# A change to a kernel

A Trainium2 kernel in Tile. Each change is traced through the code before it is run; then its result is given, and at the end why.

## The inputs

From the reference program:

~~~python
D_MODEL = 2048
BATCH = 1
SEQ = 256
DEPTH = 2
HEAD_DIM = 128
ROPE_DIM = HEAD_DIM // 4
ROPE_THETA = 500000.0
A_Q_HEADS = 16
A_KV_HEADS = 4
IDX_HEADS = 16
IDX_DIM = 64
IDX_ROPE_DIM = IDX_DIM // 4
TOPK_MAX = 256
B_GROUPS = ((128, 1), (512, 4), (2048, 16))
B_Q_HEADS = 16
B_KV_HEADS = 4
D_FF = 4 * D_MODEL
Q_BLOCK = 128
EPS = 1e-6
N_A = DEPTH // 2
N_B = DEPTH - N_A
A_Q_W = A_Q_HEADS * HEAD_DIM
A_KV_W = A_KV_HEADS * HEAD_DIM
A_QI_W = IDX_HEADS * IDX_DIM
A_IN_W = A_Q_W + 2 * A_KV_W + A_QI_W + IDX_DIM + IDX_HEADS
A_SPLITS = (A_Q_W, A_Q_W + A_KV_W, A_Q_W + 2 * A_KV_W, A_Q_W + 2 * A_KV_W + A_QI_W,
            A_Q_W + 2 * A_KV_W + A_QI_W + IDX_DIM)
B_Q_W = len(B_GROUPS) * B_Q_HEADS * HEAD_DIM
B_KV_W = B_KV_HEADS * HEAD_DIM
B_OUT_W = B_Q_HEADS * HEAD_DIM
kernel_name = "yoco_dsa_dilated_hybrid"
_drawn_inputs = setup_inputs
def setup_inputs(seed: int = 0) -> dict:
    key = jax.random.key(seed)
    ks = jax.random.split(key, 13)
    def w(k, shape):
        return jax.random.normal(k, shape, jnp.float32) * (shape[-2] ** -0.5)
    def gain(k, shape):
        return 1.0 + 0.01 * jax.random.normal(k, shape, jnp.float32)
    return {
        'x': jax.random.normal(ks[0], (BATCH, SEQ, D_MODEL), jnp.float32),
        'a_attn_norm': gain(ks[1], (N_A, D_MODEL)),
        'a_w_in': w(ks[2], (N_A, D_MODEL, A_IN_W)),
        'a_w_out': w(ks[3], (N_A, A_Q_W, D_MODEL)),
        'kv_norm': gain(ks[4], (D_MODEL,)),
        'w_kv': w(ks[5], (D_MODEL, 2 * B_KV_W)),
        'b_attn_norm': gain(ks[6], (N_B, D_MODEL)),
        'b_w_q': w(ks[7], (N_B, D_MODEL, B_Q_W)),
        'b_w_out': w(ks[8], (N_B, B_OUT_W, D_MODEL)),
        'mlp_norm': gain(ks[9], (DEPTH, D_MODEL)),
        'w_up': w(ks[10], (DEPTH, D_MODEL, D_FF)),
        'w_down': w(ks[11], (DEPTH, D_FF, D_MODEL)),
        'final_norm': gain(ks[12], (D_MODEL,)),
    }
def setup_inputs(seed=0):
    import zlib
    import numpy as np
    out = dict(_drawn_inputs(seed))
    spreads = {}
    factors = {'kv_norm': 24.421, 'b_attn_norm': 27.425, 'mlp_norm': 4.87, 'final_norm': 34.055}
    for name, (base, spread) in spreads.items():
        noise = np.random.default_rng([zlib.crc32(name.encode()), seed]).standard_normal(out[name].shape)
        drawn = base * np.exp(spread * noise) if base else spread * noise
        out[name] = __import__('jax').numpy.asarray(drawn.astype(out[name].dtype))
    for name, factor in factors.items():
        out[name] = (out[name] * factor).astype(out[name].dtype)
    return out
~~~

## The kernel

This version passes the check below.

~~~python
from collections import deque
from contextlib import ExitStack
import numpy as np
import concourse.bass as bass
import concourse.tile as tile
from concourse import mybir
from concourse.masks import make_identity
from concourse._compat import with_exitstack
F32 = mybir.dt.float32
F32R = mybir.dt.float32r
AF = mybir.ActivationFunctionType
ALU = mybir.AluOpType
AX = mybir.AxisListType
P = 128
SEQ = 256
NT = SEQ // P
D = 2048
KC = D // P
HD = 128
NH = 16
NKV = 4
REP = NH // NKV
IH = 16
ID = 64
TOPK = 64
DFF = 4 * D
EPS = 1e-6
SCALE = HD ** -0.5
WI_SCALE = (IH ** -0.5) * (ID ** -0.5)
B_GROUPS = ((128, 1), (512, 4), (2048, 16))
NG = len(B_GROUPS)
ROPE_THETA = 500000.0
RH = HD // 4
RI = ID // 4
BIG = 1e30
TAKEN = -3e38
HALF = 512
GW = 1024
SPREAD_A = (15, 14)
SPREAD_B = 15
CUT_A = 8
CUT_B = 14
Q_W = NH * HD
KV_W = NKV * HD
QI_W = IH * ID
COL_K = Q_W
COL_QI = Q_W + 2 * KV_W
COL_KI = COL_QI + QI_W
NSM = ID + IH
def shape_constants():
    out = []
    for rot in (RH, RI):
        inv = np.float32(ROPE_THETA) ** (-np.arange(0, rot, 2, dtype=np.float32) / np.float32(rot))
        ang = np.arange(SEQ, dtype=np.float32)[:, None] * inv[None, :].astype(np.float32)
        c, s = np.cos(ang), np.sin(ang)
        out += [np.concatenate([c, c], 1), np.concatenate([-s, s], 1)]
    rope = np.concatenate(out, 1).astype(np.float32)
    rope = np.ascontiguousarray(rope.reshape(NT, P, -1).transpose(1, 0, 2))
    t = np.arange(SEQ)
    causal = t[None, :] <= t[:, None]
    cm = np.where(causal, 0.0, BIG).astype(np.float32)
    cm = np.ascontiguousarray(cm.reshape(NT, P, SEQ).transpose(1, 0, 2))
    ms = []
    for b in range(NT):
        q, k = t[b * P:(b + 1) * P, None], t[None, :(b + 1) * P]
        for win, dil in B_GROUPS:
            d = q - k
            ok = (d >= 0) & (d % dil == 0) & (d // dil <= win // dil)
            ms.append(np.where(ok, 0.0, BIG))
    mb = np.ascontiguousarray(np.concatenate(ms, 1).astype(np.float32))
    return rope, cm, mb
@with_exitstack
def yoco_kernel(ctx: ExitStack, tc: tile.TileContext, x, a_norm, a_w_in, a_w_out, kv_norm, w_kv,
                b_norm, b_w_q, b_w_out, mlp_norm, w_up, w_down, final_norm, c_rope, c_causal, c_maskb, out):
    nc = tc.nc
    x2, out2 = x[0], out[0]
    const = ctx.enter_context(tc.tile_pool(name="const", bufs=1))
    hpool = ctx.enter_context(tc.tile_pool(name="hpool", bufs=1))
    xtp = ctx.enter_context(tc.tile_pool(name="xtp", bufs=8))
    wp = ctx.enter_context(tc.tile_pool(name="wp", bufs=3))
    keep = ctx.enter_context(tc.tile_pool(name="keep", bufs=1))
    wk = ctx.enter_context(tc.tile_pool(name="wk", bufs=2))
    ps = ctx.enter_context(tc.tile_pool(name="ps", bufs=6, space=bass.MemoryType.PSUM))
    ps2 = ctx.enter_context(tc.tile_pool(name="ps2", bufs=2, space=bass.MemoryType.PSUM))
    def b4(dt=F32):
        return wk.tile([P, 1024], dt, name="b4" + ("r" if dt == F32R else ""), tag="b4", bufs=4)
    def b3(dt=F32):
        return wk.tile([P, 768], dt, name="b3" + ("r" if dt == F32R else ""), tag="b3", bufs=4)
    def b2(dt=F32):
        return wk.tile([P, 512], dt, name="b2" + ("r" if dt == F32R else ""), tag="b2", bufs=10)
    def b1(dt=F32):
        return wk.tile([P, 256], dt, name="b1", tag="b1", bufs=3)
    def small(n, name):
        return wk.tile([P, n], F32, name=name, tag="small", bufs=12)
    def side():
        return ps2.tile([P, HALF], F32, name="side")
    h = [[hpool.tile([P, HALF], F32, name=f"h{t}_{s}") for s in range(4)] for t in range(NT)]
    def load_x(s):
        for t in range(NT):
            nc.sync.dma_start(h[t][s], x2[t * P:(t + 1) * P, s * HALF:(s + 1) * HALF])
    load_x(0)
    ident = const.tile([P, P], F32, name="ident")
    make_identity(nc, ident)
    rope_c = const.tile([P, NT, 2 * RH + 2 * RI], F32, name="rope_c")
    graw = b1()[:5 * KC, :P]
    gT = const.tile([P, 5 * KC], F32, name="gT")
    gains = [a_norm[0], mlp_norm[0], kv_norm, b_norm[0], mlp_norm[1]]
    for i, g in enumerate(gains):
        nc.scalar.dma_start(graw[i * KC:(i + 1) * KC, :], g.rearrange("(k p) -> k p", p=P))
    G_A, G_M0, G_KV, G_B, G_M1 = range(5)
    gps = side()
    nc.tensor.transpose(gps[:, :5 * KC], graw, ident[:5 * KC, :5 * KC])
    nc.vector.tensor_copy(gT, gps[:, :5 * KC])
    queue = deque()
    spread = [0]
    def enqueue(units, over):
        lists = [[g] * n for g, n in units]
        for i in range(max(len(l) for l in lists)):
            queue.extend(l[i] for l in lists if i < len(l))
        spread[0] = over
    def pump():
        n = -(-len(queue) // max(1, spread[0]))
        spread[0] -= 1
        for _ in range(n):
            next(queue.popleft(), None)
    def flush():
        while queue:
            next(queue.popleft(), None)
    def rope(v, heads, half, tok, idx):
        off = 2 * RH if idx else 0
        w = 2 * half
        cc = rope_c[:, tok, off:off + w].unsqueeze(1).to_broadcast([P, heads, w])
        sn = rope_c[:, tok, off + w:off + w + half].unsqueeze(1).to_broadcast([P, heads, half])
        sp = rope_c[:, tok, off + w + half:off + 2 * w].unsqueeze(1).to_broadcast([P, heads, half])
        t = wk.tile([P, 2, heads, w], F32, name="rt", tag="rt", bufs=2)
        nc.vector.tensor_tensor(t[:, 0], v[:, :, :w], cc, op=ALU.mult)
        nc.vector.tensor_tensor(t[:, 1, :, :half], v[:, :, half:w], sn, op=ALU.mult)
        nc.vector.tensor_tensor(t[:, 1, :, half:], v[:, :, :half], sp, op=ALU.mult)
        nc.vector.tensor_tensor(v[:, :, :w], t[:, 0], t[:, 1], op=ALU.add)
    def split(hi, lo, src):
        nc.scalar.copy(hi, src)
        nc.vector.tensor_tensor(lo, src, hi.bitcast(F32), op=ALU.subtract)
    def mm3(o, a_hi, a_lo, b_hi, b_lo, start, stop):
        nc.tensor.matmul(o, a_hi, b_hi, start=start, stop=False)
        nc.tensor.matmul(o, a_hi, b_lo, start=False, stop=False)
        nc.tensor.matmul(o, a_lo, b_hi, start=False, stop=stop)
    def scaled(dst, src, scale, on_act):
        if on_act:
            nc.scalar.activation(dst, src, AF.Copy, scale=scale)
        else:
            nc.vector.tensor_scalar(dst, src, scale, None, op0=ALU.mult)
    def new_xt():
        return xtp.tile([P, 4, 2, SEQ], F32R, name="xt")
    def norm_transpose(c4, which):
        sets = [new_xt() for _ in which]
        for c2 in range(2):
            pt = side().rearrange("p (c t) -> p c t", c=2)
            for j in range(2):
                cc = 2 * c2 + j
                for t in range(NT):
                    nc.tensor.transpose(pt[:, j, t * P:(t + 1) * P], h[t][c4][:, cc * P:(cc + 1) * P], ident)
            for gi, xt in zip(which, sets):
                for j in range(2):
                    cc = 2 * c2 + j
                    g = gT[:, gi * KC + 4 * c4 + cc:gi * KC + 4 * c4 + cc + 1]
                    nc.scalar.activation(xt[:, cc, 0, :], pt[:, j, :], AF.Copy, scale=g)
                    nc.vector.scalar_tensor_tensor(xt[:, cc, 1, :], pt[:, j, :], g, xt[:, cc, 0, :].bitcast(F32),
                                                   op0=ALU.mult, op1=ALU.subtract)
        return sets
    class Stats:
        def __init__(self):
            self.ss = wk.tile([P, NT, 4], F32, name="ss", tag="ss", bufs=2)
        def add(self, t, s):
            nc.scalar.activation(b2(), h[t][s], AF.Square, accum_out=self.ss[:, t, s:s + 1])
        def mean(self):
            v = wk.tile([P, NT], F32, name="rv", tag="rv", bufs=2)
            nc.vector.tensor_reduce(v, self.ss, axis=AX.X, op=ALU.add)
            nc.vector.tensor_scalar(v, v, 1.0 / D, EPS, op0=ALU.mult, op1=ALU.add)
            return v
        def inv_square(self):
            y = wk.tile([P, NT], F32, name="ri", tag="ri", bufs=2)
            nc.vector.reciprocal(y, self.mean())
            return y
        def inv(self):
            v = self.mean()
            y, u = (wk.tile([P, NT], F32, name=n, tag=n, bufs=2) for n in ("ry", "ru"))
            nc.scalar.activation(u, v, AF.Sqrt)
            nc.vector.reciprocal(y, u)
            nc.vector.tensor_tensor(u, y, y, op=ALU.mult)
            nc.vector.tensor_tensor(u, u, v, op=ALU.mult)
            nc.vector.tensor_scalar(u, u, -0.5, 1.5, op0=ALU.mult, op1=ALU.add)
            nc.vector.tensor_tensor(y, y, u, op=ALU.mult)
            return y
    def stat_of(sets):
        return lambda k, hl, t: sets[k // 4][:, k % 4, hl, t * P:(t + 1) * P]
    def load_w(w, r0, nk, cols, width):
        n = len(cols) * width
        raw = wp.tile([P, 2, GW], F32, name="wraw", bufs=3).rearrange("p a b -> p (a b)")[:, :nk * n]
        raw = raw.rearrange("p (k c) -> p k c", k=nk)
        joined = all(c == cols[0] + i * width for i, c in enumerate(cols))
        for i, c in enumerate(cols[:1] if joined else cols):
            m = n if joined else width
            nc.sync.dma_start(raw[:, :, i * width:i * width + m],
                              w[r0:r0 + nk * P, c:c + m].rearrange("(k p) c -> p k c", p=P))
        return raw
    def gemm(stat, ks, w, row0, cols, evac, width=HALF, before=None):
        wd = len(cols) * width
        parts = [(a, min(a + HALF, wd)) for a in range(0, wd, HALF)]
        acc = [[ps.tile([P, HALF], F32, name="acc") for _ in parts] for _ in range(NT)]
        for k2 in range(ks[0], ks[-1], 2):
            raw = load_w(w, row0 + k2 * P, 2, cols, width)
            for k in (k2, k2 + 1):
                if before is not None:
                    before(k)
                hi = wp.tile([P, GW], F32R, name="whi")
                lo = wp.tile([P, GW], F32R, name="wlo")
                split(hi[:, :wd], lo[:, :wd], raw[:, k - k2])
                first, last = k == ks[0], k == ks[-1]
                for t in range(NT):
                    for a, b in ((0, hi), (0, lo), (1, hi)):
                        for i, (c0, c1) in enumerate(parts):
                            nc.tensor.matmul(acc[t][i][:, :c1 - c0], stat(k, a, t), b[:, c0:c1],
                                             start=first and a == 0 and b is hi, stop=last and a == 1)
                pump()
        for t in range(NT):
            for i, (c0, c1) in enumerate(parts):
                evac(t, i, acc[t][i][:, :c1 - c0])
    def gemm_small(stat, w, col, n, evac):
        per = 8
        raw = wp.tile([P, 2, GW], F32, name="wraw").rearrange("p a b -> p (a b)")[:, :KC * n].rearrange("p (k n) -> p k n", n=n)
        nc.sync.dma_start(raw, w[:, col:col + n].rearrange("(k p) c -> p k c", p=P))
        acc = [ps.tile([P, HALF], F32, name="acc") for _ in range(NT)]
        for k0 in range(0, KC, per):
            hi = wp.tile([P, GW], F32R, name="whi")[:, :per * n].rearrange("p (k n) -> p k n", n=n)
            lo = wp.tile([P, GW], F32R, name="wlo")[:, :per * n].rearrange("p (k n) -> p k n", n=n)
            split(hi, lo, raw[:, k0:k0 + per])
            for k in range(k0, k0 + per):
                for t in range(NT):
                    mm3(acc[t][:, :n], stat(k, 0, t), stat(k, 1, t), hi[:, k - k0, :], lo[:, k - k0, :], k == 0, k == KC - 1)
        for t in range(NT):
            evac(t, acc[t][:, :n])
    def transposed_split(dst, srcs):
        pt = side()
        for j, sr in enumerate(srcs):
            nc.tensor.transpose(pt[:, j * P:(j + 1) * P], sr, ident)
        p3 = pt[:, :len(srcs) * P].rearrange("p (j t) -> p j t", t=P)
        nc.scalar.copy(dst[:, 0], p3)
        nc.vector.tensor_tensor(dst[:, 1], p3, dst[:, 0].bitcast(F32), op=ALU.subtract)
    st = Stats()
    xa = []
    rA = []
    def arrive(k):
        if k % 4 == 0 and k // 4 + 1 < 4:
            c4 = k // 4 + 1
            load_x(c4)
            xa.extend(norm_transpose(c4, [G_A]))
        for t in range(NT):
            if k % 4 == 2 + t:
                st.add(t, k // 4)
        if k == KC - 1:
            rstd = st.inv()
            rk = wk.tile([P, NT], F32, name="rk", tag="rk", bufs=2)
            nc.vector.tensor_scalar(rk, rstd, -SCALE, None, op0=ALU.mult)
            rA.extend((rstd, rk))
    xa.extend(norm_transpose(0, [G_A]))
    stat = stat_of(xa)
    kiT = keep.tile([P, 2, SEQ], F32R, name="kiT")
    wi = [keep.tile([P, IH], F32, name=f"wi{t}") for t in range(NT)]
    maskA = keep.tile([P, NT, SEQ], F32, name="maskA", tag="layer_mask")
    qiT = [[None, None] for _ in range(NT)]
    kk_ps = []
    def evac_ki(t, acc):
        rstd = rA[0]
        kk = wk.tile([P, P], F32, name="kk", bufs=1)
        nc.scalar.activation(kk[:, :ID], acc[:, :ID], AF.Copy, scale=rstd[:, t:t + 1])
        nc.vector.tensor_scalar(wi[t], acc[:, ID:], rstd[:, t:t + 1], WI_SCALE, op0=ALU.mult, op1=ALU.mult)
        rope(kk[:, :ID].unsqueeze(1), 1, RI // 2, t, True)
        nc.vector.tensor_copy(kk[:, ID:], kk[:, :ID])
        if t == 0:
            kk_ps.append(side())
        nc.tensor.transpose(kk_ps[0][:, t * P:(t + 1) * P], kk, ident)
        if t == NT - 1:
            split(kiT[:, 0], kiT[:, 1], kk_ps[0][:, :SEQ])
    def index_queries(t, s, qi):
        rope(qi.rearrange("p (h d) -> p h d", d=ID), HALF // ID, RI // 2, t, True)
        yield
        q = b4(F32R).rearrange("p (a j t) -> p a j t", a=2, j=4)
        transposed_split(q, [qi[:, j * P:(j + 1) * P] for j in range(4)])
        qiT[t][s] = q
        yield
    def select(t):
        nk = (t + 1) * P
        per = HALF // nk
        isc = b2()[:, :nk]
        nc.vector.tensor_scalar(isc, cm[:, t, :nk], -1.0, None, op0=ALU.mult)
        for p0 in range(0, IH // 2, per):
            sp = [side(), side()]
            for j in range(per):
                for e in range(2):
                    q, pr = qiT[t][(p0 + j) // 4], (p0 + j) % 4
                    r = slice(e * ID, (e + 1) * ID)
                    mm3(sp[e][:, j * nk:(j + 1) * nk], q[r, 0, pr, :], q[r, 1, pr, :], kiT[r, 0, :nk], kiT[r, 1, :nk], True, True)
            for e in range(2):
                rl = b2()
                nc.scalar.activation(rl, sp[e], AF.Relu)
                for j in range(per):
                    hh = 2 * (p0 + j) + e
                    nc.vector.scalar_tensor_tensor(isc, rl[:, j * nk:(j + 1) * nk], wi[t][:, hh:hh + 1], isc,
                                                   op0=ALU.mult, op1=ALU.add)
            yield
        for i in range(TOPK // 8):
            m8 = small(8, "m8")
            nc.vector.max(out=m8, in_=isc)
            nc.vector.match_replace(out=isc, in_to_replace=m8, in_values=isc, imm_value=TAKEN)
            if i % 2 == 1:
                yield
        nc.vector.tensor_scalar(isc, isc, -2e38, BIG, op0=ALU.is_gt, op1=ALU.mult)
        nc.vector.tensor_tensor(maskA[:, t, :nk], isc, cm[:, t, :nk], op=ALU.add)
    def evac_qi(t, s, acc):
        qi = b2()
        scaled(qi, acc, rA[0][:, t:t + 1], s == 0)
        qis[t, s] = qi
    qis = {}
    gemm(stat, range(KC), a_w_in[0], 0, (COL_QI, COL_QI + HALF), evac_qi, before=arrive)
    nc.scalar.dma_start(rope_c, c_rope)
    cm = b2().rearrange("p (t k) -> p t k", t=NT)
    nc.scalar.dma_start(cm, c_causal)
    gemm_small(stat, a_w_in[0], COL_KI, NSM, evac_ki)
    def index_all():
        for t in range(NT):
            for s in range(2):
                yield from index_queries(t, s, qis[t, s])
        yield from select(0)
        yield from select(1)
    n_index = 4 * 2 + (2 + 4) + (4 + 4) + 1
    enqueue([(index_all(), n_index)], 20)
    kT = keep.tile([P, 2, NKV, SEQ], F32R, name="kT")
    vv = [keep.tile([P, 2, KV_W], F32R, name=f"vv{t}") for t in range(NT)]
    rkv = []
    def evac_kv(t, s, acc):
        rstd, rk = rkv
        if s == 0:
            kS = b2()
            nc.scalar.activation(kS, acc, AF.Copy, scale=rk[:, t:t + 1])
            rope(kS.rearrange("p (h d) -> p h d", d=HD), NKV, RH // 2, t, False)
            transposed_split(kT[:, :, :, t * P:(t + 1) * P], [kS[:, j * P:(j + 1) * P] for j in range(4)])
        else:
            nc.scalar.activation(vv[t][:, 0], acc, AF.Copy, scale=rstd[:, t:t + 1])
            nc.vector.scalar_tensor_tensor(vv[t][:, 1], acc, rstd[:, t:t + 1], vv[t][:, 0].bitcast(F32),
                                           op0=ALU.mult, op1=ALU.subtract)
    rkv[:] = rA
    gemm(stat, range(KC), a_w_in[0], 0, (COL_K, COL_K + KV_W), evac_kv)
    def values(kvh, t, n, probs, oT):
        pTs = []
        for kb in range(t + 1):
            pT = (b4 if n == 4 else b2)(F32R).rearrange("p (a j t) -> p a j t", a=2, j=n)
            transposed_split(pT, [probs(r, kb) for r in range(n)])
            pTs.append(pT)
            yield
        po = side()[:, :n * P]
        for kb in range(t + 1):
            v = vv[kb][:, :, kvh * HD:(kvh + 1) * HD]
            mm3(po, v[:, 0], v[:, 1], pTs[kb][:, 0].rearrange("p j t -> p (j t)"),
                pTs[kb][:, 1].rearrange("p j t -> p (j t)"), kb == 0, kb == t)
        p3 = po.rearrange("p (j t) -> p j t", j=n)
        o = oT[:, :, :, t * P:(t + 1) * P]
        nc.scalar.copy(o[:, :, 0, :], p3)
        nc.vector.tensor_tensor(o[:, :, 1, :], p3, o[:, :, 0, :].bitcast(F32), op=ALU.subtract)
        yield
    def attend_a(kvh, t, qs, oT):
        rope(qs.rearrange("p (h d) -> p h d", d=HD), REP, RH // 2, t, False)
        yield
        q = b4(F32R).rearrange("p (a j t) -> p a j t", a=2, j=4)
        transposed_split(q, [qs[:, j * P:(j + 1) * P] for j in range(4)])
        yield
        nk = (t + 1) * P
        per = HALF // nk
        nm, den, rd = small(REP, "nm"), small(REP, "den"), small(REP, "rd")
        e = b4()
        for r0 in range(0, REP, per):
            sp = side()
            for r in range(r0, r0 + per):
                o = sp[:, (r - r0) * nk:(r - r0 + 1) * nk]
                mm3(o, q[:, 0, r, :], q[:, 1, r, :], kT[:, 0, kvh, :nk], kT[:, 1, kvh, :nk], True, True)
            for r in range(r0, r0 + per):
                o = sp[:, (r - r0) * nk:(r - r0 + 1) * nk]
                er = e[:, r * nk:(r + 1) * nk]
                nc.vector.tensor_tensor_reduce(er, o, maskA[:, t, :nk], 1.0, 3e38, ALU.add, ALU.min, nm[:, r:r + 1])
                nc.scalar.activation(er, er, AF.Exp, bias=nm[:, r:r + 1], scale=-1.0, accum_out=den[:, r:r + 1])
            yield
        nc.vector.reciprocal(rd, den)
        for r in range(REP):
            er = e[:, r * nk:(r + 1) * nk]
            nc.vector.tensor_scalar(er, er, rd[:, r:r + 1], None, op0=ALU.mult)
        yield
        yield from values(kvh, t, REP, lambda r, kb: e[:, r * nk + kb * P:r * nk + (kb + 1) * P], oT)
    def steps_a(t):
        return 2 + (t + 1) + 1 + (t + 1) + 1
    oTs = []
    for pair in range(2):
        got = {}
        def evac_qa(t, s, acc):
            got[s, t] = b2()
            scaled(got[s, t], acc, rA[0][:, t:t + 1], s == 0)
        gemm(stat, range(KC), a_w_in[0], 0, (pair * GW, pair * GW + HALF), evac_qa)
        flush()
        for s in range(2):
            oTs.append(new_xt())
            enqueue([(attend_a(2 * pair + s, t, got[s, t], oTs[-1]), steps_a(t)) for t in range(NT)], SPREAD_A[pair])
    def residual(stats, n, scale=None):
        def evac(t, s, acc):
            hh = h[t][2 * n + s]
            if scale is None:
                nc.vector.tensor_tensor(hh, acc, hh, op=ALU.add)
            else:
                nc.vector.scalar_tensor_tensor(hh, acc, scale()[:, t:t + 1], hh, op0=ALU.mult, op1=ALU.add)
            if stats is not None:
                stats.add(t, 2 * n + s)
        return evac
    def project(oTs, w, gains_next, cut):
        st = Stats()
        sets = [[] for _ in gains_next]
        stat = stat_of(oTs)
        for n in range(2):
            gemm(stat, range(cut), w, 0, (n * GW, n * GW + HALF), residual(None, n))
        flush()
        for n in range(2):
            gemm(stat, range(cut, KC), w, 0, (n * GW, n * GW + HALF), residual(st, n))
            for c4 in (2 * n, 2 * n + 1):
                for i, xt in enumerate(norm_transpose(c4, gains_next)):
                    sets[i].append(xt)
        return st, sets
    st, (xm,) = project(oTs, a_w_out[0], [G_M0], CUT_A)
    NE = DFF // GW
    def mlp(i, xm, st_in, gains_next):
        us = {}
        r2 = st_in.inv_square()
        def up(f):
            acc = [ps.tile([P, HALF], F32, name="acc") for _ in range(4)]
            for k4 in range(0, KC, 4):
                raw = load_w(w_up[i], k4 * P, 4, (f * HALF,), HALF)
                for k2 in range(k4, k4 + 4, 2):
                    hi = wp.tile([P, GW], F32R, name="whi").rearrange("p (k c) -> p k c", k=2)
                    lo = wp.tile([P, GW], F32R, name="wlo").rearrange("p (k c) -> p k c", k=2)
                    split(hi, lo, raw[:, k2 - k4:k2 - k4 + 2])
                    for k in range(k2, k2 + 2):
                        xk = xm[k // 4][:, k % 4]
                        for c in range(4):
                            cs = slice(c * P, (c + 1) * P)
                            def both():
                                nc.tensor.matmul(acc[c], hi[:, k - k2, cs], xk.rearrange("p a t -> p (a t)"),
                                                 start=k == 0, stop=k == KC - 1)
                            if k < KC - 1:
                                both()
                            nc.tensor.matmul(acc[c][:, :SEQ], lo[:, k - k2, cs], xk[:, 0], start=False, stop=False)
                            if k == KC - 1:
                                both()
            ut = new_xt()
            for c in range(4):
                s, q = b1(), b1()
                nc.scalar.copy(q, acc[c][:, SEQ:])
                nc.vector.tensor_tensor(s, acc[c][:, :SEQ], q, op=ALU.add)
                nc.vector.scalar_tensor_tensor(q, s, 0.0, s, op0=ALU.max, op1=ALU.mult)
                split(ut[:, c, 0], ut[:, c, 1], q)
            us[f] = ut
        st = Stats()
        sets = [[] for _ in gains_next]
        def down(e):
            last = e == NE - 1
            ustat = stat_of([us.pop(2 * e), us.pop(2 * e + 1)])
            for n in range(2):
                gemm(ustat, range(GW // P), w_down[i], e * GW, (n * GW, n * GW + HALF),
                     residual(st if last else None, n, lambda: r2))
                if last and gains_next:
                    for c4 in (2 * n, 2 * n + 1):
                        for j, xt in enumerate(norm_transpose(c4, gains_next)):
                            sets[j].append(xt)
        for e in range(NE):
            up(2 * e)
            up(2 * e + 1)
            if e:
                down(e - 1)
        down(NE - 1)
        return st, sets
    st, (xkv, xq) = mlp(0, xm, st, [G_KV, G_B])
    mb = keep.tile([P, NG * 3 * P], F32, name="mb", tag="layer_mask")
    nc.scalar.dma_start(mb, c_maskb)
    rB = st.inv()
    rkB = wk.tile([P, NT], F32, name="rk", tag="rk", bufs=2)
    nc.vector.tensor_scalar(rkB, rB, -SCALE, None, op0=ALU.mult)
    rkv[:] = [rB, rkB]
    gemm(stat_of(xkv), range(KC), w_kv, 0, (0, KV_W), evac_kv)
    PAIR = 2
    PW = PAIR * HD
    def attend_b(kvh, t, qs, oT):
        nk = (t + 1) * P
        m = mb[:, :NG * P] if t == 0 else mb[:, NG * P:]
        rope(qs.rearrange("p (h d) -> p h d", d=HD), NG * PAIR, RH // 2, t, False)
        yield
        pn = b2()
        for r in range(PAIR):
            nm = small(4, "nmb")
            e = b3()[:, :NG * nk]
            q = b3(F32R).rearrange("p (a g t) -> p a g t", a=2, g=NG)
            transposed_split(q, [qs[:, (g * PAIR + r) * HD:(g * PAIR + r + 1) * HD] for g in range(NG)])
            yield
            per = HALF // nk
            for g0 in range(0, NG, per):
                gs = range(g0, min(NG, g0 + per))
                sp = side()
                for g in gs:
                    mm3(sp[:, (g - g0) * nk:(g - g0 + 1) * nk], q[:, 0, g, :], q[:, 1, g, :],
                        kT[:, 0, kvh, :nk], kT[:, 1, kvh, :nk], True, True)
                w = len(gs) * nk
                init = 3e38 if g0 == 0 else nm[:, 0:1]
                dst = nm[:, 0:1] if g0 == 0 else nm[:, 1:2]
                nc.vector.tensor_tensor_reduce(e[:, g0 * nk:g0 * nk + w], sp[:, :w], m[:, g0 * nk:g0 * nk + w],
                                               1.0, init, ALU.add, ALU.min, dst)
                yield
            nc.scalar.activation(e, e, AF.Exp, bias=dst, scale=-1.0, accum_out=nm[:, 2:3])
            nc.vector.reciprocal(nm[:, 3:4], nm[:, 2:3])
            pr = pn[:, r * nk:(r + 1) * nk]
            nc.vector.tensor_tensor(pr, e[:, :nk], e[:, nk:2 * nk], op=ALU.add)
            nc.vector.tensor_tensor(pr, pr, e[:, 2 * nk:], op=ALU.add)
            nc.vector.tensor_scalar(pr, pr, nm[:, 3:4], None, op0=ALU.mult)
            yield
        yield from values(kvh, t, PAIR, lambda r, kb: pn[:, r * nk + kb * P:r * nk + (kb + 1) * P], oT)
    def steps_b(t):
        return 1 + PAIR * (2 + t + 1) + (t + 1) + 1
    stat = stat_of(xq)
    oTs = []
    for kvh in range(NKV):
        for pr in range(REP // PAIR):
            qb = {}
            def evac_qb(t, i, acc):
                if i == 0:
                    qb[t] = b4()[:, :NG * PW]
                scaled(qb[t][:, i * HALF:i * HALF + acc.shape[1]], acc, rB[:, t:t + 1], (i + t) % 2 == 0)
            gemm(stat, range(KC), b_w_q[0], 0, [g * Q_W + (kvh * REP + pr * PAIR) * HD for g in range(NG)], evac_qb, width=PW)
            flush()
            if pr == 0:
                oTs.append(new_xt())
            enqueue([(attend_b(kvh, t, qb[t], oTs[-1][:, pr * PAIR:(pr + 1) * PAIR]), steps_b(t)) for t in range(NT)], SPREAD_B)
    st, (xm,) = project(oTs, b_w_out[0], [G_M1], CUT_B)
    fg = [b2() for _ in range(4)]
    st, _ = mlp(1, xm, st, [])
    for s in range(4):
        nc.scalar.dma_start(fg[s], final_norm[s * HALF:(s + 1) * HALF].partition_broadcast(P))
    rstd = st.inv()
    for t in range(NT):
        for s in range(4):
            nc.vector.scalar_tensor_tensor(h[t][s], h[t][s], rstd[:, t:t + 1], fg[s], op0=ALU.mult, op1=ALU.mult)
            nc.sync.dma_start(out2[t * P:(t + 1) * P, s * HALF:(s + 1) * HALF], h[t][s])
_INS = ['x', 'a_attn_norm', 'a_w_in', 'a_w_out', 'kv_norm', 'w_kv', 'b_attn_norm', 'b_w_q', 'b_w_out',
        'mlp_norm', 'w_up', 'w_down', 'final_norm']
_OUTS = [((1, SEQ, D), 'float32')]
def kernel(**inputs):
    import concourse.bacc as _bacc
    import concourse.tile as _tile
    from concourse.bass_utils import run_bass_kernel_spmd as _run
    nc = _bacc.Bacc("TRN2", target_bir_lowering=False, num_devices=1)
    arrays, args = {}, []
    named = {n: np.ascontiguousarray(inputs[n]) for n in _INS}
    named.update(zip(('c_rope', 'c_causal', 'c_maskb'), shape_constants()))
    for name, a in named.items():
        arrays[f"in_{name}_dram"] = a
        args.append(nc.dram_tensor(f"in_{name}_dram", a.shape, mybir.dt.from_np(a.dtype), kind="ExternalInput").ap())
    for i, (shape, dtype) in enumerate(_OUTS):
        args.append(nc.dram_tensor(f"out_{i}_dram", shape, mybir.dt.from_np(np.dtype(dtype)), kind="ExternalOutput").ap())
    with _tile.TileContext(nc) as tc:
        yoco_kernel(tc, *args)
    r = _run(nc, [arrays], core_ids=[0])
    return r.results[0]["out_0_dram"]
~~~

## The check

Each version is built for the chip and then run in the instruction-level simulator with its race detector on. The run must end, and the outputs must be finite and agree with the reference within bounds. A version can fail by a data race, a semaphore race, a deadlock, NaN or inf, wrong values, a read of memory that it has not written, or a refusal by the build. The simulator fills memory that was never written with NaN and refuses most reads of bytes that still belong to an earlier tile. Tile gives a tile its slot at its first write; tiles of one tag take their slots in the order in which the code first writes them, while other ready work may be reordered; a deadlock over slots is found when the kernel is built.

## Change 1, to the kernel above

~~~diff
--- before.py
+++ after.py
@@ -38,6 +38,7 @@
 GW = 1024
 SPREAD_A = (15, 14)
 SPREAD_B = 15
+WARM = 3
 CUT_A = 8
 CUT_B = 14
 Q_W = NH * HD
@@ -70,8 +71,8 @@
     mb = np.ascontiguousarray(np.concatenate(ms, 1).astype(np.float32))
     return rope, cm, mb
 @with_exitstack
-def yoco_kernel(ctx: ExitStack, tc: tile.TileContext, x, a_norm, a_w_in, a_w_out, kv_norm, w_kv,
-                b_norm, b_w_q, b_w_out, mlp_norm, w_up, w_down, final_norm, c_rope, c_causal, c_maskb, out):
+def yoco_kernel(ctx: ExitStack, tc: tile.TileContext, x, a_w_in, a_w_out, w_kv, b_w_q, b_w_out, w_up, w_down,
+                final_norm, c_xt, c_gains, c_rope, c_causal, c_maskb, out):
     nc = tc.nc
     x2, out2 = x[0], out[0]
     const = ctx.enter_context(tc.tile_pool(name="const", bufs=1))
@@ -80,8 +81,8 @@
     wp = ctx.enter_context(tc.tile_pool(name="wp", bufs=3))
     keep = ctx.enter_context(tc.tile_pool(name="keep", bufs=1))
     wk = ctx.enter_context(tc.tile_pool(name="wk", bufs=2))
-    ps = ctx.enter_context(tc.tile_pool(name="ps", bufs=6, space=bass.MemoryType.PSUM))
-    ps2 = ctx.enter_context(tc.tile_pool(name="ps2", bufs=2, space=bass.MemoryType.PSUM))
+    ps = ctx.enter_context(tc.tile_pool(name="ps", bufs=7, space=bass.MemoryType.PSUM))
+    ps2 = ctx.enter_context(tc.tile_pool(name="ps2", bufs=1, space=bass.MemoryType.PSUM))
     def b4(dt=F32):
         return wk.tile([P, 1024], dt, name="b4" + ("r" if dt == F32R else ""), tag="b4", bufs=4)
     def b3(dt=F32):
@@ -95,22 +96,17 @@
     def side():
         return ps2.tile([P, HALF], F32, name="side")
     h = [[hpool.tile([P, HALF], F32, name=f"h{t}_{s}") for s in range(4)] for t in range(NT)]
-    def load_x(s):
-        for t in range(NT):
-            nc.sync.dma_start(h[t][s], x2[t * P:(t + 1) * P, s * HALF:(s + 1) * HALF])
-    load_x(0)
+    G_A, G_M0, G_KV, G_B, G_M1 = range(5)
+    gT = const.tile([P, 5 * KC], F32, name="gT")
+    nc.scalar.dma_start(gT, c_gains)
     ident = const.tile([P, P], F32, name="ident")
     make_identity(nc, ident)
     rope_c = const.tile([P, NT, 2 * RH + 2 * RI], F32, name="rope_c")
-    graw = b1()[:5 * KC, :P]
-    gT = const.tile([P, 5 * KC], F32, name="gT")
-    gains = [a_norm[0], mlp_norm[0], kv_norm, b_norm[0], mlp_norm[1]]
-    for i, g in enumerate(gains):
-        nc.scalar.dma_start(graw[i * KC:(i + 1) * KC, :], g.rearrange("(k p) -> k p", p=P))
-    G_A, G_M0, G_KV, G_B, G_M1 = range(5)
-    gps = side()
-    nc.tensor.transpose(gps[:, :5 * KC], graw, ident[:5 * KC, :5 * KC])
-    nc.vector.tensor_copy(gT, gps[:, :5 * KC])
+    zeros = b2()
+    nc.vector.memset(zeros, 0.0)
+    idle = side()
+    for _ in range(WARM):
+        nc.tensor.matmul(idle, zeros[:, :P], zeros, start=True, stop=True)
     queue = deque()
     spread = [0]
     def enqueue(units, over):
@@ -144,6 +140,20 @@
         nc.tensor.matmul(o, a_hi, b_hi, start=start, stop=False)
         nc.tensor.matmul(o, a_hi, b_lo, start=False, stop=False)
         nc.tensor.matmul(o, a_lo, b_hi, start=False, stop=stop)
+    def mm_wide(acc, w_hi, w_lo, xk, first, last):
+        def both():
+            nc.tensor.matmul(acc, w_hi, xk.rearrange("p a t -> p (a t)"), start=first, stop=last)
+        if not last:
+            both()
+        nc.tensor.matmul(acc[:, :SEQ], w_lo, xk[:, 0], start=False, stop=False)
+        if last:
+            both()
+    def sum_halves(acc):
+        n = acc.shape[0]
+        part, total = b1()[:n], b1()[:n]
+        nc.scalar.copy(part, acc[:, SEQ:])
+        nc.vector.tensor_tensor(total, acc[:, :SEQ], part, op=ALU.add)
+        return total
     def scaled(dst, src, scale, on_act):
         if on_act:
             nc.scalar.activation(dst, src, AF.Copy, scale=scale)
@@ -203,18 +213,19 @@
             nc.sync.dma_start(raw[:, :, i * width:i * width + m],
                               w[r0:r0 + nk * P, c:c + m].rearrange("(k p) c -> p k c", p=P))
         return raw
-    def gemm(stat, ks, w, row0, cols, evac, width=HALF, before=None):
+    def gemm(stat, ks, w, row0, cols, evac, width=HALF, before=None, first_raw=None):
         wd = len(cols) * width
         parts = [(a, min(a + HALF, wd)) for a in range(0, wd, HALF)]
         acc = [[ps.tile([P, HALF], F32, name="acc") for _ in parts] for _ in range(NT)]
         for k2 in range(ks[0], ks[-1], 2):
-            raw = load_w(w, row0 + k2 * P, 2, cols, width)
+            raw = first_raw if first_raw is not None and k2 == 0 else load_w(w, row0 + k2 * P, 2, cols, width)
             for k in (k2, k2 + 1):
                 if before is not None:
                     before(k)
                 hi = wp.tile([P, GW], F32R, name="whi")
                 lo = wp.tile([P, GW], F32R, name="wlo")
-                split(hi[:, :wd], lo[:, :wd], raw[:, k - k2])
+                for c0, c1 in parts if first_raw is not None and k == 0 else [(0, wd)]:
+                    split(hi[:, c0:c1], lo[:, c0:c1], raw[:, k - k2, c0:c1])
                 first, last = k == ks[0], k == ks[-1]
                 for t in range(NT):
                     for a, b in ((0, hi), (0, lo), (1, hi)):
@@ -225,20 +236,6 @@
         for t in range(NT):
             for i, (c0, c1) in enumerate(parts):
                 evac(t, i, acc[t][i][:, :c1 - c0])
-    def gemm_small(stat, w, col, n, evac):
-        per = 8
-        raw = wp.tile([P, 2, GW], F32, name="wraw").rearrange("p a b -> p (a b)")[:, :KC * n].rearrange("p (k n) -> p k n", n=n)
-        nc.sync.dma_start(raw, w[:, col:col + n].rearrange("(k p) c -> p k c", p=P))
-        acc = [ps.tile([P, HALF], F32, name="acc") for _ in range(NT)]
-        for k0 in range(0, KC, per):
-            hi = wp.tile([P, GW], F32R, name="whi")[:, :per * n].rearrange("p (k n) -> p k n", n=n)
-            lo = wp.tile([P, GW], F32R, name="wlo")[:, :per * n].rearrange("p (k n) -> p k n", n=n)
-            split(hi, lo, raw[:, k0:k0 + per])
-            for k in range(k0, k0 + per):
-                for t in range(NT):
-                    mm3(acc[t][:, :n], stat(k, 0, t), stat(k, 1, t), hi[:, k - k0, :], lo[:, k - k0, :], k == 0, k == KC - 1)
-        for t in range(NT):
-            evac(t, acc[t][:, :n])
     def transposed_split(dst, srcs):
         pt = side()
         for j, sr in enumerate(srcs):
@@ -249,38 +246,87 @@
     st = Stats()
     xa = []
     rA = []
+    def take_x(c4, pieces=1):
+        raw = b4().rearrange("p (c t) -> p c t", c=4)
+        n = 4 // pieces
+        for i in range(0, 4, n):
+            nc.sync.dma_start(raw[:, i:i + n], c_xt[:, 4 * c4 + i:4 * c4 + i + n, :])
+        return raw
+    def split_x(c4, raw):
+        xt = new_xt()
+        for cc in range(4):
+            g = gT[:, G_A * KC + 4 * c4 + cc:G_A * KC + 4 * c4 + cc + 1]
+            nc.scalar.activation(xt[:, cc, 0, :], raw[:, cc], AF.Copy, scale=g)
+            nc.vector.scalar_tensor_tensor(xt[:, cc, 1, :], raw[:, cc], g, xt[:, cc, 0, :].bitcast(F32),
+                                           op0=ALU.mult, op1=ALU.subtract)
+        xa.append(xt)
     def arrive(k):
-        if k % 4 == 0 and k // 4 + 1 < 4:
-            c4 = k // 4 + 1
-            load_x(c4)
-            xa.extend(norm_transpose(c4, [G_A]))
-        for t in range(NT):
-            if k % 4 == 2 + t:
-                st.add(t, k // 4)
-        if k == KC - 1:
-            rstd = st.inv()
-            rk = wk.tile([P, NT], F32, name="rk", tag="rk", bufs=2)
-            nc.vector.tensor_scalar(rk, rstd, -SCALE, None, op0=ALU.mult)
-            rA.extend((rstd, rk))
-    xa.extend(norm_transpose(0, [G_A]))
+        c4 = k // 4 + 1
+        if k % 4 == 0 and c4 < 4:
+            split_x(c4, take_x(c4))
+        if k >= 8 and k % 2 == 0:
+            s = (k - 8) // 2
+            for t in range(NT):
+                nc.sync.dma_start(h[t][s], x2[t * P:(t + 1) * P, s * HALF:(s + 1) * HALF])
+                st.add(t, s)
+    raw_x = take_x(0, 2)
     stat = stat_of(xa)
+    cols_qi = (COL_QI, COL_QI + HALF)
+    raw_w = wp.tile([P, 2, GW], F32, name="wraw", bufs=3)
+    for c in range(2):
+        nc.sync.dma_start(raw_w[:, 0, c * HALF:(c + 1) * HALF], a_w_in[0, :P, cols_qi[c]:cols_qi[c] + HALF])
+    nc.sync.dma_start(raw_w[:, 1], a_w_in[0, P:2 * P, COL_QI:COL_QI + GW])
+    split_x(0, raw_x)
     kiT = keep.tile([P, 2, SEQ], F32R, name="kiT")
     wi = [keep.tile([P, IH], F32, name=f"wi{t}") for t in range(NT)]
     maskA = keep.tile([P, NT, SEQ], F32, name="maskA", tag="layer_mask")
     qiT = [[None, None] for _ in range(NT)]
-    kk_ps = []
-    def evac_ki(t, acc):
-        rstd = rA[0]
-        kk = wk.tile([P, P], F32, name="kk", bufs=1)
-        nc.scalar.activation(kk[:, :ID], acc[:, :ID], AF.Copy, scale=rstd[:, t:t + 1])
-        nc.vector.tensor_scalar(wi[t], acc[:, ID:], rstd[:, t:t + 1], WI_SCALE, op0=ALU.mult, op1=ALU.mult)
-        rope(kk[:, :ID].unsqueeze(1), 1, RI // 2, t, True)
-        nc.vector.tensor_copy(kk[:, ID:], kk[:, :ID])
-        if t == 0:
-            kk_ps.append(side())
-        nc.tensor.transpose(kk_ps[0][:, t * P:(t + 1) * P], kk, ident)
-        if t == NT - 1:
-            split(kiT[:, 0], kiT[:, 1], kk_ps[0][:, :SEQ])
+    qis = {}
+    def evac_qi(t, s, acc):
+        qis[t, s] = b2()
+        if s == 0:
+            nc.scalar.copy(qis[t, s], acc)
+        else:
+            nc.vector.tensor_copy(qis[t, s], acc)
+    gemm(stat, range(KC), a_w_in[0], 0, cols_qi, evac_qi, before=arrive, first_raw=raw_w)
+    nc.scalar.dma_start(rope_c, c_rope)
+    cm = b2().rearrange("p (t k) -> p t k", t=NT)
+    nc.scalar.dma_start(cm, c_causal)
+    def index_keys():
+        raw = wp.tile([P, 2, GW], F32, name="wraw", bufs=3).rearrange("p a b -> p (a b)")[:, :KC * NSM]
+        nc.sync.dma_start(raw.rearrange("p (k n) -> p k n", n=NSM),
+                          a_w_in[0, :, COL_KI:COL_KI + NSM].rearrange("(k p) c -> p k c", p=P))
+        acc = ps.tile([P, HALF], F32, name="acc")[:NSM]
+        per = KC // 2
+        for k0 in range(0, KC, per):
+            hi = wp.tile([P, GW], F32R, name="whi")[:, :per * NSM]
+            lo = wp.tile([P, GW], F32R, name="wlo")[:, :per * NSM]
+            split(hi, lo, raw[:, k0 * NSM:(k0 + per) * NSM])
+            for k in range(k0, k0 + per):
+                xk = xa[k // 4][:, k % 4]
+                r = slice((k - k0) * NSM, (k - k0 + 1) * NSM)
+                mm_wide(acc, hi[:, r], lo[:, r], xk, k == 0, k == KC - 1)
+        both = sum_halves(acc)
+        pt = side()
+        for t in range(NT):
+            nc.tensor.transpose(pt[:, t * P:t * P + NSM], both[:, t * P:(t + 1) * P], ident[:NSM, :NSM])
+        rstd = st.inv()
+        rk = wk.tile([P, NT], F32, name="rk", tag="rk", bufs=2)
+        nc.vector.tensor_scalar(rk, rstd, -SCALE, None, op0=ALU.mult)
+        rA.extend((rstd, rk))
+        kps = side()
+        for t in range(NT):
+            r = rstd[:, t:t + 1]
+            kk = wk.tile([P, P], F32, name="kk", bufs=1)
+            src = pt[:, t * P:t * P + NSM]
+            nc.scalar.activation(kk[:, :ID], src[:, :ID], AF.Copy, scale=r)
+            nc.vector.tensor_scalar(wi[t], src[:, ID:], r, r, op0=ALU.mult, op1=ALU.mult)
+            nc.vector.tensor_scalar(wi[t], wi[t], WI_SCALE, None, op0=ALU.mult)
+            rope(kk[:, :ID].unsqueeze(1), 1, RI // 2, t, True)
+            nc.vector.tensor_copy(kk[:, ID:], kk[:, :ID])
+            nc.tensor.transpose(kps[:, t * P:(t + 1) * P], kk, ident)
+        split(kiT[:, 0], kiT[:, 1], kps[:, :SEQ])
+    index_keys()
     def index_queries(t, s, qi):
         rope(qi.rearrange("p (h d) -> p h d", d=ID), HALF // ID, RI // 2, t, True)
         yield
@@ -316,16 +362,6 @@
                 yield
         nc.vector.tensor_scalar(isc, isc, -2e38, BIG, op0=ALU.is_gt, op1=ALU.mult)
         nc.vector.tensor_tensor(maskA[:, t, :nk], isc, cm[:, t, :nk], op=ALU.add)
-    def evac_qi(t, s, acc):
-        qi = b2()
-        scaled(qi, acc, rA[0][:, t:t + 1], s == 0)
-        qis[t, s] = qi
-    qis = {}
-    gemm(stat, range(KC), a_w_in[0], 0, (COL_QI, COL_QI + HALF), evac_qi, before=arrive)
-    nc.scalar.dma_start(rope_c, c_rope)
-    cm = b2().rearrange("p (t k) -> p t k", t=NT)
-    nc.scalar.dma_start(cm, c_causal)
-    gemm_small(stat, a_w_in[0], COL_KI, NSM, evac_ki)
     def index_all():
         for t in range(NT):
             for s in range(2):
@@ -432,7 +468,7 @@
         return st, sets
     st, (xm,) = project(oTs, a_w_out[0], [G_M0], CUT_A)
     NE = DFF // GW
-    def mlp(i, xm, st_in, gains_next):
+    def mlp(i, xm, st_in, gains_next, final=None):
         us = {}
         r2 = st_in.inv_square()
         def up(f):
@@ -443,34 +479,26 @@
                     hi = wp.tile([P, GW], F32R, name="whi").rearrange("p (k c) -> p k c", k=2)
                     lo = wp.tile([P, GW], F32R, name="wlo").rearrange("p (k c) -> p k c", k=2)
                     split(hi, lo, raw[:, k2 - k4:k2 - k4 + 2])
-                    for k in range(k2, k2 + 2):
-                        xk = xm[k // 4][:, k % 4]
-                        for c in range(4):
-                            cs = slice(c * P, (c + 1) * P)
-                            def both():
-                                nc.tensor.matmul(acc[c], hi[:, k - k2, cs], xk.rearrange("p a t -> p (a t)"),
-                                                 start=k == 0, stop=k == KC - 1)
-                            if k < KC - 1:
-                                both()
-                            nc.tensor.matmul(acc[c][:, :SEQ], lo[:, k - k2, cs], xk[:, 0], start=False, stop=False)
-                            if k == KC - 1:
-                                both()
+                    for c in range(4):
+                        cs = slice(c * P, (c + 1) * P)
+                        for k in (k2, k2 + 1):
+                            mm_wide(acc[c], hi[:, k - k2, cs], lo[:, k - k2, cs], xm[k // 4][:, k % 4], k == 0, k == KC - 1)
             ut = new_xt()
             for c in range(4):
-                s, q = b1(), b1()
-                nc.scalar.copy(q, acc[c][:, SEQ:])
-                nc.vector.tensor_tensor(s, acc[c][:, :SEQ], q, op=ALU.add)
+                s, q = sum_halves(acc[c]), b1()
                 nc.vector.scalar_tensor_tensor(q, s, 0.0, s, op0=ALU.max, op1=ALU.mult)
                 split(ut[:, c, 0], ut[:, c, 1], q)
             us[f] = ut
         st = Stats()
         sets = [[] for _ in gains_next]
-        def down(e):
+        def down(e, final=None):
             last = e == NE - 1
             ustat = stat_of([us.pop(2 * e), us.pop(2 * e + 1)])
             for n in range(2):
-                gemm(ustat, range(GW // P), w_down[i], e * GW, (n * GW, n * GW + HALF),
-                     residual(st if last else None, n, lambda: r2))
+                evac = residual(st if last else None, n, lambda: r2)
+                if final is not None:
+                    evac = final(st, n, evac)
+                gemm(ustat, range(GW // P), w_down[i], e * GW, (n * GW, n * GW + HALF), evac)
                 if last and gains_next:
                     for c4 in (2 * n, 2 * n + 1):
                         for j, xt in enumerate(norm_transpose(c4, gains_next)):
@@ -480,7 +508,7 @@
             up(2 * e + 1)
             if e:
                 down(e - 1)
-        down(NE - 1)
+        down(NE - 1, final)
         return st, sets
     st, (xkv, xq) = mlp(0, xm, st, [G_KV, G_B])
     mb = keep.tile([P, NG * 3 * P], F32, name="mb", tag="layer_mask")
@@ -543,25 +571,52 @@
             enqueue([(attend_b(kvh, t, qb[t], oTs[-1][:, pr * PAIR:(pr + 1) * PAIR]), steps_b(t)) for t in range(NT)], SPREAD_B)
     st, (xm,) = project(oTs, b_w_out[0], [G_M1], CUT_B)
     fg = [b2() for _ in range(4)]
-    st, _ = mlp(1, xm, st, [])
     for s in range(4):
         nc.scalar.dma_start(fg[s], final_norm[s * HALF:(s + 1) * HALF].partition_broadcast(P))
-    rstd = st.inv()
-    for t in range(NT):
-        for s in range(4):
-            nc.vector.scalar_tensor_tensor(h[t][s], h[t][s], rstd[:, t:t + 1], fg[s], op0=ALU.mult, op1=ALU.mult)
+    def finish(t, st):
+        ssum, v, u, y = (small(1, n) for n in ("fs", "fv", "fu", "fy"))
+        nc.vector.tensor_reduce(ssum, st.ss[:, t], axis=AX.X, op=ALU.add)
+        nc.vector.tensor_scalar(v, ssum, 1.0 / D, EPS, op0=ALU.mult, op1=ALU.add)
+        nc.scalar.activation(u, v, AF.Sqrt)
+        nc.vector.reciprocal(y, u)
+        nc.vector.scalar_tensor_tensor(u, y, v, y, op0=ALU.mult, op1=ALU.mult)
+        nc.vector.tensor_scalar(u, u, -0.5, 1.5, op0=ALU.mult, op1=ALU.add)
+        nc.vector.tensor_tensor(y, y, u, op=ALU.mult)
+        for s in (2, 0, 3, 1):
+            if s < 2:
+                nc.scalar.activation(h[t][s], h[t][s], AF.Copy, scale=y)
+            else:
+                nc.vector.scalar_tensor_tensor(h[t][s], h[t][s], y, fg[s], op0=ALU.mult, op1=ALU.mult)
             nc.sync.dma_start(out2[t * P:(t + 1) * P, s * HALF:(s + 1) * HALF], h[t][s])
-_INS = ['x', 'a_attn_norm', 'a_w_in', 'a_w_out', 'kv_norm', 'w_kv', 'b_attn_norm', 'b_w_q', 'b_w_out',
-        'mlp_norm', 'w_up', 'w_down', 'final_norm']
+    def final(st, n, evac):
+        def first(t, s, acc):
+            evac(t, s, acc)
+            nc.vector.tensor_tensor(h[t][s], h[t][s], fg[s], op=ALU.mult)
+            if (t, s) == (NT - 1, 1):
+                nc.scalar.activation(small(1, "warm"), fg[0][:, :1], AF.Sqrt, scale=0.0)
+        def second(t, s, acc):
+            evac(t, s, acc)
+            if s == 1:
+                finish(t, st)
+        return second if n else first
+    mlp(1, xm, st, [], final)
+_INS = ['x', 'a_w_in', 'a_w_out', 'w_kv', 'b_w_q', 'b_w_out', 'w_up', 'w_down', 'final_norm']
 _OUTS = [((1, SEQ, D), 'float32')]
+def laid_out(inputs):
+    named = {n: np.ascontiguousarray(inputs[n]) for n in _INS}
+    named['xt'] = np.ascontiguousarray(inputs['x'][0].T.reshape(KC, P, SEQ).transpose(1, 0, 2))
+    gains = [inputs['a_attn_norm'][0], inputs['mlp_norm'][0], inputs['kv_norm'], inputs['b_attn_norm'][0],
+             inputs['mlp_norm'][1]]
+    named['gains'] = np.ascontiguousarray(np.stack(gains).reshape(-1, P).T)
+    named.update(zip(('c_rope', 'c_causal', 'c_maskb'), shape_constants()))
+    return named
 def kernel(**inputs):
     import concourse.bacc as _bacc
     import concourse.tile as _tile
     from concourse.bass_utils import run_bass_kernel_spmd as _run
     nc = _bacc.Bacc("TRN2", target_bir_lowering=False, num_devices=1)
     arrays, args = {}, []
-    named = {n: np.ascontiguousarray(inputs[n]) for n in _INS}
-    named.update(zip(('c_rope', 'c_causal', 'c_maskb'), shape_constants()))
+    named = laid_out({n: np.asarray(a) for n, a in inputs.items()})
     for name, a in named.items():
         arrays[f"in_{name}_dram"] = a
         args.append(nc.dram_tensor(f"in_{name}_dram", a.shape, mybir.dt.from_np(a.dtype), kind="ExternalInput").ap())
~~~

### Trace

**Step 1. Inventory, in diff order.**
- `WARM = 3` is a new constant. The signature drops the raw gains and `kv_norm` and adds `c_xt`, `c_gains`.
- Pools: `ps` goes from 6 to 7 buffers, `ps2` from 2 to 1; tag `side` then has one bank.
- Prologue: `gT` comes by DMA; `graw` and its transpose go; `zeros` (`b2`) and `idle` (`side`) feed three warm-up matmuls.
- `mm_wide` and `sum_halves` (two `b1` tiles) are factored out.
- `gemm` gains `first_raw` and splits its first k in two column parts.
- `gemm_small` goes.
- `take_x`, `split_x` (`b4`, `xt`), a new `arrive`, and `raw_w` (`wraw`).
- `evac_qi` copies unscaled. `index_keys` uses `wraw`, one `acc` of 80 partitions, `pt`, `kps` (both `side`), `kk`.
- `mlp` uses the helpers, with k inside c; `down` takes `final`.
- The tail gets `finish`, `final`, `small(1, …)`; `fg` loads move before `mlp`.
- The host adds `laid_out`.

**Step 2. Pools and bank count.** 7 + 1 = 8 banks of 2 KiB, which is what the Trainium skill gives for PSUM. `gemm` takes 4 `acc` tiles, `up` takes 4, `index_keys` takes 1; 7 are available. Space fits. The remaining concern is every place that holds two `side` tiles at once: `select` and `index_keys`.

**Step 3. Host and signature.** `_INS` gives x, a_w_in, a_w_out, w_kv, b_w_q, b_w_out, w_up, w_down, final_norm; then xt, gains, c_rope, c_causal, c_maskb. The signature has the same order. `xt` is [128, 16, 256] with element (p, k, t) = x[t, 128k + p]. `gains` stacks 5 × 2048, reshapes to 80 × 128 and transposes to [128, 80]: column gi·16 + k, as `gT` is indexed. Both agree.

**Step 4. Warm-up.** `nc.vector.memset(zeros, 0.0)` writes all 512 columns before the matmuls read them. Each matmul is 128 × 512 into one bank with `start=True`. `idle` is never read, so its release depends on the three matmuls only, and the slot comes back to `side`.

**Step 5. Gemm with `before=arrive`.** `split_x(0, raw_x)` fills `xa[0]` before the gemm is traced. At k = 0, `arrive` loads chunk 1; at k = 4, chunk 2; at k = 8, chunk 3; `stat(12, …)` uses `xa[3]`. At k = 8, 10, 12, 14, s = 0..3: both h tiles load and `st.add` reads them. All eight columns of `ss` are written before `st.inv()`. For `raw_w`, row 0 arrives in two halves and row 1 as 1024 columns from COL_QI, covering both column blocks. The split at k = 0 writes columns 0:512 and 512:1024 of `hi` and `lo`, so every column read is written.

**Step 6. `index_keys` up to the transposes.** `raw` is 16·80 = 1280 floats of 2048. `hi` holds 8·80 = 640 of 1024. `mm_wide` at k = 0 issues `both` with start over 512 columns, then the lo product on the first 256. At k = 15 the lo product goes first, then `both` with stop. `acc` is 80 partitions. `sum_halves` makes [80, 256]; one PSUM operand enters the add, and `part` lies in SBUF. The transposes write `pt[:, 0:80]` and `pt[:, 128:208]`, 128 partitions each, with `ident[:80, :80]`. Shapes agree.

**Step 7. Two `side` tiles in `index_keys`.** After the transposes `pt` owns the only `side` slot. Next:
`kps = side()`
then for t = 0: `kk = wk.tile([P, P], F32, name="kk", bufs=1)`, the activation reading `pt[:, 0:64]` into `kk`, the `wi[0]` scaling reading `pt[:, 64:80]`, rope, the copy, and `nc.tensor.transpose(kps[:, 0:128], kk, ident)`. That transpose is the first write of `kps`, so it needs the slot that `pt` holds.
Question: can `pt` be released before it? Its accessors include t = 1: `nc.scalar.activation(kk[:, :ID], src[:, :ID], …)` with `src = pt[:, 128:208]`. This read follows in the code but may be scheduled early if its output has a place.

**Step 8. Can the t = 1 read move ahead?** Its destination is the second `kk` tile, and tag `kk` has `bufs=1`. The first `kk` occupies that slot until all its accessors are done; the last of them is the transpose of step 7. So:
- the transpose of kk(0) into `kps` needs `pt` released;
- the release of `pt` needs the t = 1 activation into kk(1);
- the first write of kk(1) needs kk(0) released;
- the release of kk(0) needs the transpose of kk(0) into `kps`.

The ring closes on slots alone. Reordering other work does not open it: the activation into kk(1) remains an accessor of `pt` without a destination. In the old code `kk_ps` had a second `side` bank and the source was a `ps` bank, so no edge ran from `kps` to `pt`.

**Step 9. `select`.** `sp = [side(), side()]` writes sp[0] and sp[1] alternately. With t = 0, per = 4: the j = 0, e = 1 matmuls need sp[0] gone. The remaining sp[0] matmuls and its Relu into an `rl` from `b2` do not depend on sp[1], so the scheduler can pull them ahead. That pair has no ring of its own; it only serialises.

**Step 10. Other `side` users.** `transposed_split`, `norm_transpose`, `attend_a`, `attend_b` and `values` each finish one `side` tile before the next begins. In `values`, `po` starts after both `pT` splits. These only serialise.

**Step 11. Values and operands elsewhere.** Queries are unscaled; `wi` carries r twice, and r is positive, so it passes through Relu. `nc.vector.tensor_scalar(wi[t], src[:, ID:], r, r, …)` has two fp32 pointer scalars, the same dtype as the Trainium skill asks. In `finish`, s = 0, 1 were already multiplied by `fg` in `first`, after `evac` had added to the sums of squares. `u = y·v·y` then −0.5u + 1.5 is the earlier Newton step. `fg` takes 4 of 10 `b2` slots through the second `mlp`; `Stats.add` needs others, and six remain. No build-time shape refusal appears before scheduling.

**Step 12. Weighing.** The one fault found is the slot ring among `pt`, `kps` and the two `kk` tiles. It holds on every schedule, because each edge is a slot release or a data read. It would be met during the build's slot scheduling, ahead of any simulated value. The forecast is a deadlock.

Verdict before the run: it deadlocks (chance of passing: 3 in 100).

### Result

The version deadlocked.

~~~text
DeadlockException: Deadlock detected!
Tile kk_541 (needed by I-542, InstActivation from kernel.py::322) is waiting for a slot of tag 'kk' (without tag= or offset=, a tile's tag is its name) of pool 'wk' (bufs=1); all of that tag's slots are held by kk_530.
Tile side_529 (needed by I-540, InstMatmult from kernel.py::327) is waiting for a slot of tag 'side' (without tag= or offset=, a tile's tag is its name) of pool 'ps2' (bufs=1); all of that tag's slots are held by side_513.
Tile acc_1424 (needed by I-1434, InstMatmult from kernel.py::233) is waiting for a slot of tag 'acc' (without tag= or offset=, a tile's tag is its name) of pool 'ps' (bufs=7); all of that tag's slots are held by acc_1117, acc_1118, acc_1119, acc_1120, acc_1423, acc_557, acc_559.
Tile whi_1545 (needed by I-1547, InstTensorCopy from kernel.py::137) is waiting for a slot of tag 'whi' (without tag= or offset=, a tile's tag is its name) of pool 'wp' (bufs=3); all of that tag's slots are held by whi_1429, whi_1455, whi_1489.
Tile wraw_1699 (needed by I-1700, InstDMACopy from kernel.py::213) is waiting for a slot of tag 'wraw' (without tag= or offset=, a tile's tag is its name) of pool 'wp' (bufs=3); all of that tag's slots are held by wraw_1487, wraw_1577, wraw_1638.
If the tiles on a line above must be live at the same time, raise bufs= for their tag or give some of them another tag.
  line 625, in kernel: with _tile.TileContext(nc) as tc:
~~~

## Trying a fix

Steps 7 and 8 found it: kk_541 waits for kk_530, the sole `kk` tile; side_529 is `kps`, side_513 is `pt`. The acc, whi and wraw lines are work queued behind. The repair must take `pt` off tag `side`; `ps` has banks to spare, and SBUF needs nothing.

~~~diff
--- before.py
+++ after.py
@@ -308,5 +308,5 @@
                 mm_wide(acc, hi[:, r], lo[:, r], xk, k == 0, k == KC - 1)
         both = sum_halves(acc)
-        pt = side()
+        pt = ps.tile([P, HALF], F32, name="acc")
         for t in range(NT):
             nc.tensor.transpose(pt[:, t * P:t * P + NSM], both[:, t * P:(t + 1) * P], ident[:NSM, :NSM])
~~~

The first transpose into `kps` no longer needs `pt` released, so the first `kk` can go and the second can be written. `pt` with the `acc` of `index_keys` and the next gemm's four makes six of seven banks; PSUM stays at eight. The remaining risk is `select`, where sp[1] waits for sp[0]: the later sp[0] matmuls must be scheduled ahead of the waiting one. They depend on nothing in sp[1], so a pass is likely. Chance of passing: 84 in 100.

The patched version passed the check.

The run confirms that moving `pt` into `ps` opens the ring, and that `select` builds and runs with one `side` slot; the patched version was not run on a chip. The patch cures the fault and keeps `ps2` at one bank; it gives up one of the seven `acc` slots while `pt` lives. "the sole `kk` tile" is false: there are two `kk` tiles and one slot. "The repair must take `pt` off tag `side`" is too strict: a second `side` slot, with `ps` back at six, would also open the ring, since `kps` could then be written while `pt` still holds its slot.

## Why change 1 failed

Tile's rule decides this: a tile takes its slot at its first write and returns it after every accessor, later readers included. Two tiles of a tag with one slot are therefore safe only where the older one's remaining accessors can all run before the newer one's first write. Before the change two things protected these lines: `side` had two slots, and `evac_ki` read its source from an `acc` tile of `ps`, so no reader of the source held back the slot that `kk_ps` took.

On a chip. The build stops while the instructions are being ordered, so no program exists and nothing reaches a chip.

The trace in hindsight. The forecast was right. Steps 7 and 8 decided it, and they hold. The passing run of the patched version bears out step 9: with one `side` slot, `select` has no ring of its own. The same run covers the pool count of step 2 and the values and operands of step 11; the stopped build had left the values untested.

To carry over. When a change cuts a tag's `bufs` or moves a source into that tag, find each place where more of its tiles are alive together than it has slots, and check whether the remaining accessors, reads and writes alike, of the tile whose slot is needed can run before the newer tile's first write, given the slots that those accessors themselves need.
